# A change to a kernel

A Trainium2 kernel in raw Bass. Each change is traced through the code before it is run; then its result is given, and at the end why.

## The inputs

From the reference program:

~~~python
D_MODEL = 1024
BATCH = 1
SEQ = 256
DEPTH = 1
CHUNK = 64
NORM_EPS = 1e-5
SB_HEADS = 8
SB_HEAD_DIM = 64
SB_WIDTH = SB_HEADS * SB_HEAD_DIM
Q_BLOCK = 128
POOL_WINDOWS = (2, 4, 8, 16)
POOL_GROUPS = len(POOL_WINDOWS)
POOL_GROUP_DIM = 128
POOL_WIDTH = POOL_GROUPS * POOL_GROUP_DIM
MIX_WIDTH = SB_WIDTH + POOL_WIDTH
IN_PROJ_WIDTH = 3 * SB_WIDTH + POOL_WIDTH
N_EXPERTS = 32
TOP_K = 4
D_FF = D_MODEL
SWIGLU_LIMIT = 7.0
SWIGLU_ALPHA = 1.702
EXPERT_BLOCK = 256
kernel_name = "stickbreak_pool_hybrid_moe"
_drawn_inputs = setup_inputs
def setup_inputs(seed: int = 0) -> dict:
    key = jax.random.key(seed)
    ks = jax.random.split(key, 17)
    f32 = jnp.float32
    nrm = lambda k, shape, s: jax.random.normal(k, shape, f32) * s
    L = DEPTH
    return {
        "x": jax.random.normal(ks[0], (BATCH, SEQ, D_MODEL), f32),
        "norm1_g": 1.0 + nrm(ks[1], (L, D_MODEL), 0.02),
        "w_in": nrm(ks[2], (L, D_MODEL, IN_PROJ_WIDTH), D_MODEL ** -0.5),
        "sb_norm_g": 1.0 + nrm(ks[3], (L, SB_WIDTH), 0.02),
        "w_pool": nrm(ks[4], (L, POOL_GROUPS, POOL_GROUP_DIM, POOL_GROUP_DIM), POOL_GROUP_DIM ** -0.5),
        "pool_scale": 1.0 + nrm(ks[5], (L, POOL_GROUPS, POOL_GROUP_DIM), 0.02),
        "w_out": nrm(ks[6], (L, MIX_WIDTH, D_MODEL), MIX_WIDTH ** -0.5),
        "norm2_g": 1.0 + nrm(ks[7], (L, D_MODEL), 0.02),
        "w_router": nrm(ks[8], (L, D_MODEL, N_EXPERTS), D_MODEL ** -0.5),
        "b_router": nrm(ks[9], (L, N_EXPERTS), 0.01),
        "w_gate_up": nrm(ks[10], (L, N_EXPERTS, D_MODEL, 2 * D_FF), D_MODEL ** -0.5),
        "b_gate_up": nrm(ks[11], (L, N_EXPERTS, 2 * D_FF), 0.02),
        "w_down": nrm(ks[12], (L, N_EXPERTS, D_FF, D_MODEL), D_FF ** -0.5),
        "b_down": nrm(ks[13], (L, N_EXPERTS, D_MODEL), 0.02),
        "final_norm_g": 1.0 + nrm(ks[14], (D_MODEL,), 0.02),
    }
def setup_inputs(seed=0):
    import zlib
    import numpy as np
    out = dict(_drawn_inputs(seed))
    spreads = {}
    factors = {'b_router': 2.869, 'b_gate_up': 6.653, 'b_down': 7.547, 'final_norm_g': 2.869}
    for name, (base, spread) in spreads.items():
        noise = np.random.default_rng([zlib.crc32(name.encode()), seed]).standard_normal(out[name].shape)
        drawn = base * np.exp(spread * noise) if base else spread * noise
        out[name] = __import__('jax').numpy.asarray(drawn.astype(out[name].dtype))
    for name, factor in factors.items():
        out[name] = (out[name] * factor).astype(out[name].dtype)
    return out
~~~

## The kernel

This version passes the check below. Parts that the changes do not touch are left out, as marked.

~~~python
from contextlib import ExitStack
import concourse.bass as bass
from concourse import mybir
F32 = mybir.dt.float32
I32 = mybir.dt.int32
BF16 = mybir.dt.bfloat16
ALU = mybir.AluOpType
ACT = mybir.ActivationFunctionType
AX_X = mybir.AxisListType.X
P = 128
EPS = 1e-5
TOP_K = 4
# ... lines 13 to 15 left out
SLOTS = 64
SENTINEL = 2.0e38
TAKEN = 3.0e38
def build(nc, x, norm1_g, w_in, sb_norm_g, w_pool, pool_scale, w_out, norm2_g, w_router, b_router,
          w_gate_up, b_gate_up, w_down, b_down, final_norm_g, out):
    _, S, D = x.shape
    NIN = w_in.shape[2]
    _, NE, _, F2 = w_gate_up.shape
    F = F2 // 2
    SBW = sb_norm_g.shape[1]
    _, NG, GC, _ = w_pool.shape
    HD = 64
    TT = S // P
    KD = D // P
    KF = F // P
    NPAIR = SBW // P
    HALF = 512
    assert (S, D, F, NIN, NE, SBW, NG, GC) == (256, 1024, 1024, 2048, 32, 512, 4, 128)
    CHUNK = 2048
    RING = 16
    UP_CHUNKS = KD
    DOWN_CHUNKS = KF // 2
    PER_EXPERT = UP_CHUNKS + DOWN_CHUNKS
    BODY = 4
    FIRST = 8
    NLOOP = (NE - FIRST) // BODY
# ... lines 42 to 67 stand in the diff
    LAST_SINGLE = 40
    rows = {
        "wgu": w_gate_up.rearrange("l e d f -> (l e d) f"),
        "wd": w_down.rearrange("l e f d -> (l e f) d"),
        "bgu": b_gate_up.rearrange("l e (r c) -> (l e) r c", c=HALF),
    }
    with ExitStack() as ctx:
        def sb(name, shape, dt=F32):
            return ctx.enter_context(nc.sbuf_tensor(name, shape, dt))
        def sem(name):
            return ctx.enter_context(nc.semaphore(name))
# ... lines 79 to 94 left out
        def part(lo, n, a=None):
            v = area[:, lo:lo + n]
            return v if a is None else v.rearrange("p (a b) -> p a b", a=a)
# ... lines 98 to 107 left out
        xT = part(0, 1024, KD)
# ... lines 109 to 112 left out
        wide = sb("wide", [P, D])
# ... lines 114 to 125 left out
        wrouter = sb("wrouter", [P, KD, NE])
# ... lines 127 to 129 left out
        vecs = sb("vecs", [16, P])
        vecT = sb("vecT", [P, 24])
        ident = sb("ident", [P, P])
        masks = sb("masks", [P, 4 * P])
        negtri, negones, before, headmean = [masks[:, P * i:P * (i + 1)] for i in range(4)]
# ... lines 135 to 137 left out
        ones = sb("ones", [P, P], BF16)
        before_b = sb("before_b", [P, P], BF16)
# ... lines 140 to 146 stand in the diff
        edge = sb("edge", [P, NG, 16])
        gate = sb("gate", [P, TT, NE])
# ... lines 149 to 153 left out
        acc = ctx.enter_context(nc.psum_tensor("acc", [P, TT, D], F32))
        bank = [acc[:, b // 2, (b % 2) * HALF:(b % 2 + 1) * HALF] for b in range(4)]
# ... lines 156 to 158 left out
        def d_step(src, k):
            lo = (k // 2) * 2 * P
            return src[:, lo + k % 2:lo + 2 * P:2]
        BG, BU, BY, BM = bank[4], bank[5], bank[6], bank[7]
        x_in = [sem(f"x_in{i}") for i in range(TT)]
        vecs_in = [sem(f"vecs_in{i}") for i in range(4)]
# ... lines 165 to 173 stand in the diff
        chunks_used = sem("chunks_used")
        gain_ok = sem("gain_ok")
        row_c, sel_ok = sem("row_c"), sem("sel_ok")
        out_done = sem("out_done")
        consts, ones_c, pool_c, iota_f, edge_c = map(sem, ("consts", "ones_c", "pool_c", "iota_f", "edge_c"))
        vec_t, vec_c, g1_c = sem("vec_t"), sem("vec_c"), sem("g1_c")
        warm = sem("warm")
        ssq, rtd, rinv, xn_ok = map(sem, ("ssq", "rtd", "rinv", "xn_ok"))
        tr, tr_c, tr_a, wrouter_c = map(sem, ("tr", "tr_c", "tr_a", "wrouter_c"))
        qk_ok, v_ok, u_ok, wo_half = map(sem, ("qk_ok", "v_ok", "u_ok", "wo_half"))
        q_c, k_c, v_c, v2_c, u_c = map(sem, ("q_c", "k_c", "v_c", "v2_c", "u_c"))
        win_add, win_out, mix_ok = map(sem, ("win_add", "win_out", "mix_ok"))
        z_ok, t1, t2, t3, l_add, l_ok, zc_ok, a_exp, a_ok, o_ok, o_c, sq_ok, ms_ok = map(
            sem, ("z_ok", "t1", "t2", "t3", "l_add", "l_ok", "zc_ok", "a_exp", "a_ok", "o_ok", "o_c",
                  "sq_ok", "ms_ok"))
        hs_rt, hs_inv, sbn = map(sem, ("hs_rt", "hs_inv", "sbn"))
        pool_ok, poolT_ok = sem("pool_ok"), sem("poolT_ok")
        wo_ok, x2_ok = sem("wo_ok"), sem("x2_ok")
        lp_ok, lp_c, g0_ok, x0_ok = map(sem, ("lp_ok", "lp_c", "g0_ok", "x0_ok"))
        lg_ok, lg_c, mx, ntop, t8, mr, mask_ok, ex_ok, exm_ok, den, gate_ok = map(
            sem, ("lg_ok", "lg_c", "mx", "ntop", "t8", "mr", "mask_ok", "ex_ok", "exm_ok", "den",
                  "gate_ok"))
        maskb_ok, rank_ok, rank_c, cnt_m, flag_ok, gtab_ok, gT_ok, gT_c, bd_ok = map(
            sem, ("maskb_ok", "rank_ok", "rank_c", "cnt_m", "flag_ok", "gtab_ok", "gT_ok", "gT_c",
                  "bd_ok"))
        pick_ok, info_ok, info_c, scat_ok, ga_ok, gb_ok, xa_ok, xb_ok = map(
            sem, ("pick_ok", "info_ok", "info_c", "scat_ok", "ga_ok", "gb_ok", "xa_ok", "xb_ok"))
        gc_ok, uc_ok, sig_ok, t_ok, h_ok, hT_ok, hT_c, y_lo, y_hi, comb_ok = map(
            sem, ("gc_ok", "uc_ok", "sig_ok", "t_ok", "h_ok", "hT_ok", "hT_c",
                  "y_lo", "y_hi", "comb_ok"))
        n_up, n_y, n_acc = map(sem, ("n_up", "n_y", "n_acc"))
        pre_ok, gain_c, y30, y31, *last_in = map(
# ... lines 206 to 211 stand in the diff
            if slot >= RING:
                return part((slot - RING + 1) * CHUNK, 2 * CHUNK)
            return ring[:, slot * CHUNK:(slot + 2) * CHUNK]
# ... lines 215 to 220 stand in the diff
            lo = s * D + half * HALF
            return place(slot)[:, lo:lo + HALF]
        OUT_PARTS = [(0, 0, 0, HALF), (0, 1, HALF, HALF), (1, 2, 0, HALF), (1, 3, HALF, 2 * P),
# ... lines 224 to 229 stand in the diff
            for tt in range(TT):
                sp.dma_start(xres[:, tt, :], x[0, tt * P:(tt + 1) * P, :]).then_inc(x_in[tt], 16)
            for k in range(KD):
                sp.dma_start(w_qk[:, k, :], w_in[0, k * P:(k + 1) * P, 0:2 * SBW]).then_inc(
                    wqk_in[k], 16)
            for w, col, done in ((w_v, 2 * SBW, wv_in), (w_u, 3 * SBW, wu_in)):
# ... lines 236 to 262 stand in the diff
                    sp.wait_ge(qk_ok, 1)
                elif s == 4:
                    sp.wait_ge(v_ok, 1)
                elif s == 6:
                    sp.wait_ge(u_ok, 2)
                elif s == RING:
                    sp.wait_ge(z_ok, NPAIR)
                    sp.wait_ge(o_ok, NPAIR)
                    sp.wait_ge(pool_ok, 2)
                elif s == RING + 2:
                    sp.wait_ge(ms_ok, NPAIR)
                elif s in (8, 10):
                    sp.wait_ge(wo_half, 1 + (s - 8) // 2)
                elif s == 11:
# ... lines 277 to 301 stand in the diff
                        sp.wait_ge(chunks_used, last_use(m0 + c) + 1)
# ... lines 303 to 311 stand in the diff
                for r in range(BODY):
                    load_expert(i * BODY + (FIRST + BODY + r), r * PER_EXPERT)
            base = NE - BODY
            for r in range(2):
                load_expert(base + r, r * PER_EXPERT)
            base *= PER_EXPERT
            for r, c, m in LAST_LOADS:
                if m is None:
                    load_two(base // PER_EXPERT + 2 + r, c, RING + c - 4)
                elif m < LAST_SINGLE:
                    sp.wait_ge(chunks_used, base + m + 2 - RING)
                    load_two(base // PER_EXPERT + 2 + r, c, slot_of(m))
                else:
                    for n in range(2):
                        sp.wait_ge(chunks_used, base + m + n + 1 - RING)
                        src = rows_of(NE - 1, c + n, 1)
                        dst = place(slot_of(m) + n).rearrange("p (s f) -> p s f", s=src.shape[1])
                        sp.dma_start(dst, src).then_inc(
                            last_in[(m - LAST_SINGLE) // 2] if n else chunk_in[slot_of(m) // 2], 16)
            sp.wait_ge(fin, 1)
            sp.dma_start(out[0, 0:P, :], xn[:, 0, :]).then_inc(out_done, 16)
            sp.wait_ge(fin, 2)
            sp.dma_start(out[0, P:2 * P, HALF:D], xn[:, 1, HALF:D]).then_inc(out_done, 16)
            sp.wait_ge(out_done, 48)
        @block.gpsimd
        def _(pool):
            g = nc.gpsimd
            g.memset(ident[:], 0.0).then_inc(pool_c, 1)
# ... lines 340 to 361 left out
            for gr in range(NG):
                pool.wait_ge(u_c, gr // 2 + 1)
                src = uT[:, gr, :]
                for lev in range(gr + 1):
# ... lines 366 to 370 left out
                    dst = win[lev % 2]
# ... lines 372 to 374 left out
                    src = dst
        @block.scalar
        def _(act):
            a = nc.scalar
            for i, (src, lo, n) in enumerate(((norm1_g, 0, 8), (sb_norm_g, 8, 4),
                                              (pool_scale, 12, 4))):
                v = src[0, :, :] if len(src.shape) == 3 else src.rearrange("l (r c) -> (l r) c", c=P)
                act.dma_start(vecs[lo:lo + n, :], v).then_inc(vecs_in[i], 16)
# ... lines 383 to 400 left out
            act.dma_start(wrouter[:].rearrange("p (c s) e -> p c s e", s=2), w_router[0].rearrange(
                "(c p s) e -> p c s e", p=P, s=2)).then_inc(
# ... lines 403 to 412 stand in the diff
            for b in range(2):
                a.activation(qkT[:, 2 * b:2 * b + 2, :],
# ... lines 415 to 478 left out
            a.activation(stat[:, 6:7], stat[:, 4:5], ACT.Sqrt, scale=1.0 / D, bias=epsc[:]).then_inc(rtd, 1)
# ... lines 480 to 483 left out
            a.activation(stat[:, 9:10], stat[:, 5:6], ACT.Copy, scale=1.0 / D, bias=EPS).then_inc(ssq, 1)
# ... lines 485 to 488 left out
            a.activation(xn[:, 1, HALF:D], xres[:, 1, HALF:D], ACT.Square,
                         accum_out=stat[:, 8:9]).then_inc(ssq, 1)
            act.wait_ge(ssq, 6)
            a.activation(stat[:, 7:8], stat[:, 8:9], ACT.Sqrt, scale=1.0 / D,
                         bias=stat[:, 9:10]).then_inc(rtd, 1)
            for tt in range(TT):
# ... lines 495 to 500 stand in the diff
                for c in range(2):
                    act.wait_ge(gain_ok, c + 1)
                    a.activation(fgrow[:, c * HALF:(c + 1) * HALF], (BY, BU)[c][:], ACT.Copy).then_inc(
# ... lines 504 to 507 left out
            def fast_hidden(e, dst=hidT):
                act.wait_ge(hT_ok, e + 1)
                a.activation(dst, BG[:].rearrange("p (j t) -> p j t", j=4), ACT.Copy).then_inc(hT_c, 1)
            def rows_out(used, r):
                act.wait_ge(chunks_used, used)
                lo = (r % 2) * SLOTS
                a.activation(ypair[lo:lo + SLOTS, 0:HALF], BY[0:SLOTS, :], ACT.Copy).then_inc(y_lo, 1)
            def fast_expert(e, r, gains=False):
                fast_sigmoid(e)
                if gains:
                    last_gains()
# ... lines 519 to 525 stand in the diff
                            act.wait_ge(gc_ok, n)
                            a.activation(BG[:], gatec, ACT.Sigmoid, scale=ALPHA).then_inc(sig_ok, 1)
                            act.wait_ge(hT_ok, n)
                            a.activation(hidT_all[:, 4 * hf:4 * hf + 4, :],
# ... lines 530 to 535 stand in the diff
                fast_sigmoid(0)
                fast_hidden(0)
# ... lines 538 to 544 stand in the diff
                    for r in range(2):
                        fast_expert(q * 2 + (2 + r), r)
# ... lines 547 to 554 left out
                act.wait_ge(chunks_used, NE * PER_EXPERT - DOWN_CHUNKS)
                a.activation(ylast(0, 0), BY[0:SLOTS, :], ACT.Copy).then_inc(y30, 1)
                act.wait_ge(chunks_used, NE * PER_EXPERT)
                a.activation(ylast(1, 0), BM[0:SLOTS, :], ACT.Copy).then_inc(y31, 1)
            for tt in range(TT):
# ... lines 560 to 565 left out
                a.activation(stat[:, 10 + tt:11 + tt], stat[:, 8 + tt:9 + tt], ACT.Sqrt,
                             scale=1.0 / D, bias=epsc[:]).then_inc(frt, 1)
# ... lines 568 to 571 left out
            act.dma_start(out[0, P:2 * P, 0:HALF], xn[:, 1, 0:HALF]).then_inc(out_done, 16)
        @block.vector
        def _(dve):
# ... lines 575 to 787 left out
            def gathered(q, p, kh, ready, done, src=BM):
                dve.wait_ge(ready, q + 1)
                v.tensor_tensor(xT[:, 4 * kh:4 * kh + 4, :],
                                src[:].rearrange("p (k t) -> p k t", k=4),
                                G2[:, 4 * kh:4 * kh + 4].unsqueeze(2).to_broadcast([P, 4, P]),
                                ALU.mult).then_inc(done, 1)
# ... lines 794 to 805 left out
            def gathered_first(k, n, src, ready, nth, done):
                dve.wait_ge(ready, nth)
                lo = k % 4 * P
                v.tensor_tensor(xT[:, k:k + n, :],
                                src[:, lo:lo + n * P].rearrange("p (k t) -> p k t", k=n),
                                G2[:, k:k + n].unsqueeze(2).to_broadcast([P, n, P]),
                                ALU.mult).then_inc(done, 1)
# ... lines 813 to 823 left out
            for tt in range(TT):
                v.tensor_scalar(gate[:, tt, :], exm[:, tt, :], stat[:, 14 + tt:15 + tt], None,
# ... lines 826 to 828 left out
            for tt in range(TT):
                v.tensor_copy(gtab[:, tt, 0:NE // 2, 0:2],
# ... lines 831 to 837 stand in the diff
                dve.wait_ge(ready[0], ready[1])
                v.tensor_scalar(gatec, gbank[:], LIMIT, None, ALU.min).then_inc(gc, 1)
                if before_up is not None:
# ... lines 841 to 845 left out
                                       op1=ALU.mult).then_inc(tm, 1)
                dve.wait_ge(tm, n)
                dve.wait_ge(sg, n)
                v.tensor_tensor(upc, upc, BG[:], ALU.mult).then_inc(hh, 1)
            def add_x2():
                dve.wait_ge(bd_ok, 1)
                for tt in range(TT):
                    for hf in range(2):
                        b = bank[2 * tt + hf]
                        v.tensor_tensor(b, b, xres[:, tt, hf * HALF:(hf + 1) * HALF], ALU.add).then_inc(
                            pre_ok, 1)
            def rows_out(e, r, used=None):
                dve.wait_ge(chunks_used, (e + 1) * PER_EXPERT if used is None else used)
                lo = (r % 2) * SLOTS
                v.tensor_copy(ypair[lo:lo + SLOTS, HALF:D], BY[SLOTS:P, :]).then_inc(y_hi, 1)
# ... lines 861 to 890 left out
            def last_pair():
# ... lines 892 to 896 left out
                dve.wait_ge(chunks_used, used + DOWN_CHUNKS)
                v.tensor_copy(ylast(0, 1), BY[SLOTS:P, :]).then_inc(y30, 1)
                dve.wait_ge(chunks_used, used + 2 * DOWN_CHUNKS)
                v.tensor_copy(ylast(1, 1), BM[SLOTS:P, :]).then_inc(y31, 1)
            def first_pair():
                pick_rows(1)
                swiglu(1, (chunks_used, UP_CHUNKS), BG, BU, gc_ok, uc_ok, sig_ok, t_ok, h_ok)
                scatter_matrix(0, 0)
# ... lines 905 to 910 stand in the diff
                rows_out(0, 0, 2 * UP_CHUNKS + DOWN_CHUNKS)
                gathered(1, 1, 0, ga_ok, xa_ok)
                scatter_matrix(1, 1, False)
                add_x2()
                rows_out(1, 1)
                gathered(1, 1, 1, gb_ok, xb_ok)
            def fast_pair(q, p):
# ... lines 918 to 923 left out
                swiglu(2 * q + 2, (chunks_used, q * (2 * PER_EXPERT) + (PER_EXPERT + UP_CHUNKS)), BG, BU, gc_ok, uc_ok, sig_ok, t_ok, h_ok)
                choose_bias(2 * q + 2)
                gathered(q + 1, 1 - p, 0, ga_ok, xa_ok)
# ... lines 927 to 932 stand in the diff
                                    ALU.mult).then_inc(diag_ok, 1)
                for tt in range(TT):
                    for dst, lo, n in ((many[0], 0, 4), (many[1], 4, 2), (many[2], 6, 2)):
                        kh, k = lo // 4, lo % 4
                        dve.wait_ge(tr, 10 + 2 * tt + kh)
                        v.tensor_tensor(
                            dst[:, :, tt * P:(tt + 1) * P],
                            bank[4 + 2 * tt + kh][:, k * P:(k + n) * P].rearrange("p (k t) -> p k t", k=n),
                            G2[:, lo:lo + n].unsqueeze(2).to_broadcast([P, n, P]),
                            ALU.mult).then_inc(tr_c, 1)
                dve.wait_ge(bd_ok, 1)
                for tt in range(TT):
                    for hf in range(2):
                        rows = xres[:, tt, hf * HALF:(hf + 1) * HALF]
                        v.tensor_tensor(rows, rows, bank[2 * tt + hf], ALU.add).then_inc(n_acc, 1)
                with dve.Fori(0, NE) as e:
                    for tt in range(TT):
                        for hf in range(2):
                            swiglu(e * 4 + (2 * tt + hf + 1), (n_up, e * 2 + (tt + 1)), bank[hf],
# ... lines 952 to 957 left out
                        for hf in range(2):
                            v.scalar_tensor_tensor(
                                out=xres[:, tt, hf * HALF:(hf + 1) * HALF], in0=bank[5 + hf][:],
                                scalar=gate[:, tt, bass.ds(e, 1)],
                                in1=xres[:, tt, hf * HALF:(hf + 1) * HALF], op0=ALU.mult,
                                op1=ALU.add).then_inc(n_acc, 1)
                dve.wait_ge(n_acc, 4 * NE + 4)
                for tt in range(TT):
                    v.tensor_copy(acc[:, tt, :], xres[:, tt, :]).then_inc(sum_ok, 1)
# ... lines 967 to 973 stand in the diff
                fast_pair(1, 1)
                with dve.Fori(0, NE // BODY - 2) as i:
# ... lines 976 to 985 left out
            v.tensor_tensor(xres[:, 1, 0:HALF], bank[2], fgrow[:, 0:HALF], ALU.mult).then_inc(fmul, 1)
# ... lines 987 to 990 left out
            v.scalar_tensor_tensor(out=xn[:, 1, HALF:D], in0=bank[3], scalar=stat[:, 11:12],
                                   in1=fgrow[:, HALF:D], op0=ALU.mult, op1=ALU.mult).then_inc(fin, 1)
        @block.tensor
        def _(pe):
            t = nc.tensor
            def mm(o, l, r, start=False, stop=False):
                return t.matmul(o, l, r, start=start, stop=stop, skip_group_check=True)
# ... lines 998 to 1005 left out
            t.transpose(bank[0][:, 0:16], vecs[:], ident[0:16, 0:16]).then_inc(vec_t, 1)
# ... lines 1007 to 1022 left out
            for k in range(KD):
# ... lines 1024 to 1029 left out
                for c in range(8):
                    m = mm(bank[c // 2][:, (c % 2) * S:(c % 2 + 1) * S],
                           w_qk[:, k, c * P:(c + 1) * P], hT[:, k, :],
                           start=(k == 0 and c % 2 == 0), stop=(k == KD - 1 and c % 2 == 1))
            m.then_inc(qk_ok, 1)
            def project_v(steps):
# ... lines 1036 to 1043 stand in the diff
                if k == KD - 1:
# ... lines 1045 to 1052 stand in the diff
                               start=(k == 0 and c % 2 == 0), stop=(k == KD - 1 and c % 2 == 1))
                if k == KD - 1:
# ... lines 1055 to 1092 left out
            def map_pooled(b):
                if b == 0:
                    pe.wait_ge(wpool_in, 16)
                for g in (2 * b, 2 * b + 1):
                    pe.wait_ge(mix_ok, g + 1)
                    m = mm(bank[6 + b][:, (g % 2) * S:(g % 2 + 1) * S], wpool[:, g, :],
# ... lines 1099 to 1106 stand in the diff
                else:
                    pe.wait_ge(sbn, r + 1)
                for tt, b, lo, w in OUT_PARTS[n:n + parts]:
                    m = mm(bank[b][:, 0:w], mixT[r][:, tt * P:(tt + 1) * P], w_o[:, k, lo:lo + w],
# ... lines 1111 to 1195 left out
            logits((6, 7)).then_inc(lg_ok, 1)
# ... lines 1197 to 1206 left out
            mm(bank[2][:, 2 * NE:3 * NE], ones[:], mask_b[:, 1, :], stop=True).then_inc(rank_ok, 1)
# ... lines 1208 to 1212 left out
            def gather(q, kh, free, done):
# ... lines 1214 to 1221 left out
                m.then_inc(done, 1)
            def gather_first(lo, n, dst, done, used=0):
                for k in range(lo, lo + n):
                    for tt in range(TT):
# ... lines 1226 to 1228 left out
                        if used and k == lo and tt == 0:
                            m.then_inc(chunks_used, used)
                m.then_inc(done, 1)
            add_bias(BU, 64)
            pe.wait_ge(pickr_ok, 1)
            gather_first(0, 1, BM, g0_ok)
# ... lines 1235 to 1248 stand in the diff
                    pe.wait_ge(chunk_in[slot // 2], i * between + 16 * loads_of(m, False))
                return slot
            ring_at = {(r, c + n): m if m is None else m + n for r, c, m in LAST_LOADS for n in range(2)}
            def last_slot(r, c):
                m = ring_at[r, c]
                if m is None:
                    pair = (RING + c - 4) // 2
                    pe.wait_ge(chunk_in[pair], 16 * (signals(pair) + 1))
# ... lines 1257 to 1260 left out
                return chunk_wait(NLOOP - 1, m, False)
# ... lines 1262 to 1273 left out
            def up_step(i, n, body0, k, cols, banks=(BG, BU)):
                slot = chunk_wait(i, n, body0)
                for gu, b in enumerate(banks):
                    for hf in range(2):
                        m = mm(b[hf * SLOTS:(hf + 1) * SLOTS, :], xT[:, k, cols],
                               up_w(slot, gu, hf), stop=(k == KD - 1))
                return m
            pe.wait_ge(x0_ok, 1)
            for k in range(EARLY):
# ... lines 1283 to 1291 stand in the diff
            def turn_hidden(e):
                pe.wait_ge(h_ok, e + 1)
                for j in range(4):
                    m = t.transpose(BG[:, j * P:(j + 1) * P], upc[:, j::4], ident[:])
                m.then_inc(hT_ok, 1)
            def first_pair():
                first = [slice(0, SLOTS), slice(SLOTS, 2 * SLOTS)]
                gather_first(2, 2, bank[1], ga_ok, EARLY)
                pe.wait_ge(x0_ok, 2)
                for k in range(EARLY, KD):
# ... lines 1302 to 1310 left out
                    up_step(0, k, True, k, first[0]).then_inc(chunks_used, 1)
# ... lines 1312 to 1314 left out
                for k in range(KD):
# ... lines 1316 to 1324 left out
                    up_step(0, UP_CHUNKS + k, True, k, first[1], bank[0:2]).then_inc(chunks_used, 1)
                pe.wait_ge(hT_c, 1)
                for c in range(DOWN_CHUNKS):
                    if c == 2:
                        turn_hidden(1)
                    down_step(c, chunk_wait(0, 2 * UP_CHUNKS + c, True))
                pe.wait_ge(uc_ok, 2)
                pe.wait_ge(gT_c, 1)
# ... lines 1333 to 1337 left out
                for c in range(DOWN_CHUNKS):
                    if c == 2:
                        gather(1, 1, xa_ok, gb_ok)
                    down_step(c, chunk_wait(0, 2 * UP_CHUNKS + DOWN_CHUNKS + c, True), hid1)
            def down_step(c, slot, src=hidT, dst=BY):
                for s in range(2):
                    f = 2 * c + s
                    half, j = f // 4, f % 4
# ... lines 1346 to 1374 left out
            def last_pair():
                e = NE - 2
                def up(r):
                    for k in range(KD):
                        slot = last_slot(r, k)
# ... lines 1380 to 1410 left out
            def fast_expert(i, r, q, p, body0, last=False):
# ... lines 1412 to 1422 left out
                for k in range(KD):
                    if second and k == 4:
                        pe.wait_ge(xb_ok, q + 1)
                    up_step(i, m0 + k, body0, k, cols).then_inc(chunks_used, 1)
# ... lines 1427 to 1445 left out
                for c in range(DOWN_CHUNKS):
                    down_step(c, chunk_wait(i, m0 + UP_CHUNKS + c, body0))
# ... lines 1448 to 1460 left out
            with pe.Else():
                turn_gates()
                pe.wait_ge(gT_c, 1)
# ... lines 1464 to 1474 left out
                def all_tokens(i, r, first, last=False):
                    e = r if first else i * BODY + (FIRST + r)
# ... lines 1477 to 1483 stand in the diff
                    for tt in range(TT):
                        for b in range(4):
                            lo = 64 * (b // 2)
                            col = SLOTS * (b % 2)
                            m = mm(bank[b][:], sel[lo:lo + 64, col:col + 1].to_broadcast([64, P]),
                                   bias[lo:lo + 64, :], start=True)
                            if used and tt == 0 and b == 0:
                                m.then_inc(chunks_used, used)
                        for k in range(KD):
                            slot = at(k)
# ... lines 1494 to 1497 left out
                        m.then_inc(n_up, 1)
# ... lines 1499 to 1508 left out
                        for f in range(KF):
                            slot = at(UP_CHUNKS + f // 2)
# ... lines 1511 to 1542 left out
~~~

## The check

Each version is built for the chip and then run in the instruction-level simulator with its race detector on. The run must end, and the outputs must be finite and agree with the reference within bounds. A version can fail by a data race, a semaphore race, a deadlock, NaN or inf, wrong values, a read of memory that it has not written, or a refusal by the build. The simulator fills memory that was never written with NaN and refuses most reads of bytes that still belong to an earlier tile.

## Change 1, to the kernel above

~~~diff
--- before.py
+++ after.py
@@ -42,26 +42,31 @@
     PER_BODY = BODY * PER_EXPERT
     EXTRA = 6
     PLACES = RING + EXTRA
-    ORDER = [*range(12, 16), *range(0, 8), *range(RING, RING + 4), *range(8, 12), RING + 4, RING + 5]
-    FIRST_PLACES = [ORDER[n % PLACES] for n in range(FIRST * PER_EXPERT)]
-    NEXT_SLOT = next(p for p in ORDER[FIRST * PER_EXPERT % PLACES:] if p < RING)
+    FRONT, LATE = [12, 13, 14, 15, 0, 1], [RING + 4, RING + 5]
+    BACK = [*range(2, 8), *range(RING, RING + 4), *range(8, 12)]
+    ONCE, SIXTH, ONCE_PLACE = 7, 6, PLACES
+    FIRST_PLACES = FRONT + [RING + 5, ONCE_PLACE] + BACK + LATE
+    FIRST_ROUND = len(FIRST_PLACES)
+    FIRST_PLACES += [(FRONT + BACK + LATE)[n % PLACES] for n in range(FIRST * PER_EXPERT - FIRST_ROUND)]
+    NEXT_SLOT = BACK[0]
+    assert len(FIRST_PLACES) == FIRST * PER_EXPERT and FIRST_PLACES[-1] == FRONT[-1]
     assert PER_BODY % RING == 0 and UP_CHUNKS == 8 and DOWN_CHUNKS == 4
     assert PLACES % 2 == 0 and NEXT_SLOT % 2 == 0 and FIRST % BODY == 0
     def slot_of(n, first=False):
         return FIRST_PLACES[n] if first else (NEXT_SLOT + n) % RING
-    SPLIT = (18, 20, 22)
+    SINGLE = (20, 21, 22, 23, 24, 25)
     FIRST_PAIR = [(r, c) for r in range(2) for c in range(UP_CHUNKS)]
     FIRST_PAIR += [(r, UP_CHUNKS + c) for r in range(2) for c in range(DOWN_CHUNKS)]
-    def signals(pair):
-        return sum(1 + (n in SPLIT) for n in range(0, FIRST * PER_EXPERT, 2)
-                   if slot_of(n, True) // 2 == pair)
+    def signals(pair, chunks=FIRST * PER_EXPERT):
+        return sum(FIRST_PLACES[n] // 2 == pair for n in range(chunks)
+                   if n not in (SIXTH, ONCE) and (n in SINGLE or n % 2 == 0))
     def loads_of(n, first):
         if first:
-            return sum(1 + (m in SPLIT) for m in range(n % PLACES & ~1, n + 1, PLACES))
+            return signals(FIRST_PLACES[n] // 2, (n | 1) + 1)
         return signals(slot_of(n) // 2) + n // RING + 1
-    def last_use(n):
-        return max(m for m in range(FIRST * PER_EXPERT)
-                   if slot_of(m, True) // 2 == slot_of(n) // 2)
+    def last_use(n, first=False):
+        return max(m for m in range(n if first else FIRST * PER_EXPERT)
+                   if slot_of(m, True) // 2 == slot_of(n, first) // 2)
     LAST_LOADS = [(0, c, 24 + c) for c in range(0, 8, 2)]
     LAST_LOADS += [(1, c, 32 + c if c < 4 else None) for c in range(0, 8, 2)]
     LAST_LOADS += [(r, 8 + c, 36 + 4 * r + c) for r in range(2) for c in (0, 2)]
@@ -140,7 +145,7 @@
         mask_b = sb("mask_b", [P, TT, NE], BF16)
         scat = [masks[:, 2 * P:4 * P], wrouter[:].rearrange("p k e -> p (k e)")]
         pick0 = scat[0].rearrange("p (a b) -> p a b", a=TT)
-        gateT, fg = scat[1][:, 0:P], vecs[0:8, :]
+        gateT, bdown, fg = xT[:, 0:2, :], wrouter[:].rearrange("p k e -> p (k e)"), vecs[0:8, :]
         many = [part(0, 4 * S, 4), masks[:].rearrange("p (a b) -> p a b", a=2),
                 small.rearrange("p (a b) -> p a b", a=2)]
         iota = sb("iota", [P, S])
@@ -165,9 +170,8 @@
         wpool_in, wrouter_in, brow_in, bdown_in, fg_in = map(
             sem, ("wpool_in", "wrouter_in", "brow_in", "bdown_in", "fg_in"))
         wqk_in = [sem(f"wqk_in{i}") for i in range(8)]
-        wv_in = [sem(f"wv_in{i}") for i in range(2)]
-        wu_in = [sem(f"wu_in{i}") for i in range(2)]
-        wout_in = [sem(f"wout_in{i}") for i in range(4)]
+        wv_in, wu_in, wout_in = sem("wv_in"), sem("wu_in"), sem("wout_in")
+        six_in, once_in, swap_in = map(sem, ("six_in", "once_in", "swap_in"))
         chunk_in = [sem(f"chunk_in{i}") for i in range(PLACES // 2)]
         pickr_ok, diag_ok, lg_s = map(sem, ("pickr_ok", "diag_ok", "lg_s"))
         bias_in = sem("bias_in")
@@ -206,6 +210,8 @@
             sem, ("pre_ok", "gain_c", "y30", "y31", "last_in0", "last_in1"))
         sum_ok, fsq, frt, finv, fmul, fin, fin_a = map(
             sem, ("sum_ok", "fsq", "frt", "finv", "fmul", "fin", "fin_a"))
+        def once_half(gu):
+            return wide[:] if gu == 0 else part(1024, 1024)
         def pair_place(slot):
             if slot >= RING + 4:
                 return late[:]
@@ -215,6 +221,8 @@
         def place(slot):
             return pair_place(slot & ~1)[:, (slot % 2) * CHUNK:(slot % 2 + 1) * CHUNK]
         def up_w(slot, gu, half):
+            if slot == ONCE_PLACE:
+                return once_half(gu)[:, half * HALF:(half + 1) * HALF]
             lo = gu * F + half * HALF
             return place(slot)[:, lo:lo + HALF]
         def down_w(slot, s, half):
@@ -224,6 +232,13 @@
                      (1, 7, HALF + 2 * P, 2 * P)]
         def head_rms(j):
             return xn[:, 0, S * j:S * (j + 1)]
+        def rows_of(e, c, n):
+            if c < UP_CHUNKS:
+                src = rows["wgu"][bass.ds(e * D + (c // 2) * 2 * P, 2 * P), :]
+                return src.rearrange("(p s) f -> p s f", s=2)[:, c % 2:c % 2 + n, :]
+            c -= UP_CHUNKS
+            src = rows["wd"][bass.ds(e * F + (c // 2) * 4 * P, 4 * P), :]
+            return src.rearrange("(p s) f -> p s f", s=4)[:, 2 * (c % 2):2 * (c % 2) + 2 * n, :]
         block = ctx.enter_context(nc.Block())
         @block.sync
         def _(sp):
@@ -236,27 +251,23 @@
                 for c in range(2):
                     sp.dma_start(w[:, 4 * c:4 * c + 4, :],
                                  w_in[0, c * HALF:(c + 1) * HALF, col:col + SBW].rearrange(
-                                     "(k p) n -> p k n", p=P)).then_inc(done[c], 16)
+                                     "(k p) n -> p k n", p=P)).then_inc(done, 16)
             for c in range(4):
                 row = WO_ROWS[c] * P
                 sp.dma_start(w_o[:, 2 * c:2 * c + 2, :],
                              w_out[0, row:row + 2 * P, :].rearrange("(s p) n -> p s n", s=2)
-                             ).then_inc(wout_in[c], 16)
-            def rows_of(e, c, n):
-                if c < UP_CHUNKS:
-                    src = rows["wgu"][bass.ds(e * D + (c // 2) * 2 * P, 2 * P), :]
-                    return src.rearrange("(p s) f -> p s f", s=2)[:, c % 2:c % 2 + n, :]
-                c -= UP_CHUNKS
-                src = rows["wd"][bass.ds(e * F + (c // 2) * 4 * P, 4 * P), :]
-                return src.rearrange("(p s) f -> p s f", s=4)[:, 2 * (c % 2):2 * (c % 2) + 2 * n, :]
+                             ).then_inc(wout_in, 16)
             def load_two(e, c, s):
                 src = rows_of(e, c, 2)
                 dst = pair_place(s).rearrange("p (s f) -> p s f", s=src.shape[1])
                 sp.dma_start(dst, src).then_inc(chunk_in[s // 2], 16)
-            def load_one(e, c, s):
+            def load_one(e, c, s, done=None):
                 src = rows_of(e, c, 1)
                 dst = place(s).rearrange("p (s f) -> p s f", s=src.shape[1])
-                sp.dma_start(dst, src).then_inc(chunk_in[s // 2], 16)
+                sp.dma_start(dst, src).then_inc(chunk_in[s // 2] if done is None else done, 16)
+            def load_once(gu):
+                sp.dma_start(once_half(gu).unsqueeze(1),
+                             rows_of(*FIRST_PAIR[ONCE], 1)[:, :, gu * F:(gu + 1) * F]).then_inc(once_in, 16)
             def free_first(n):
                 s = slot_of(n, True)
                 if 0 <= s < 4:
@@ -277,25 +288,30 @@
                     sp.wait_ge(wo_ok, 4)
                 elif s == RING + 4:
                     sp.wait_ge(ssq, 6)
-            def first_expert(r):
-                for n in range(r * PER_EXPERT, (r + 1) * PER_EXPERT, 2):
-                    e, c = FIRST_PAIR[n] if r < 2 else (r, n - r * PER_EXPERT)
-                    s = slot_of(n, True)
-                    if n in SPLIT:
-                        for h in range(2):
-                            if n >= PLACES:
-                                sp.wait_ge(chunks_used, n + h + 1 - PLACES)
-                            elif s + h == RING + 5:
-                                continue
-                            else:
-                                free_first(n + h)
-                            load_one(e, c + h, s + h)
-                        continue
-                    if n < PLACES:
-                        free_first(n)
-                    else:
-                        sp.wait_ge(chunks_used, n + 2 - PLACES)
-                    load_two(e, c, s)
+            def chunk(n):
+                return FIRST_PAIR[n] if n < 2 * PER_EXPERT else (n // PER_EXPERT, n % PER_EXPERT)
+            def first_loads():
+                load_one(*chunk(SIXTH), RING + 5, six_in)
+                for n in (0, 2, 4, *range(8, 20, 2)):
+                    free_first(n)
+                    load_two(*chunk(n), slot_of(n, True))
+                load_once(0)
+                for n in (20, 21, 22):
+                    free_first(n)
+                    load_one(*chunk(n), slot_of(n, True))
+                sp.wait_ge(lg_ok, 2)
+                load_once(1)
+                for n in (24, 25):
+                    sp.wait_ge(chunks_used, n - FIRST_ROUND + 1)
+                    load_one(*chunk(n), slot_of(n, True))
+                for n in (26, 28):
+                    sp.wait_ge(chunks_used, last_use(n, True) + 1)
+                    load_two(*chunk(n), slot_of(n, True))
+                sp.wait_ge(chunks_used, SIXTH + 1)
+                load_one(*chunk(23), RING + 5)
+                for n in range(30, FIRST * PER_EXPERT, 2):
+                    sp.wait_ge(chunks_used, last_use(n, True) + 1)
+                    load_two(*chunk(n), slot_of(n, True))
             def load_expert(e, m0, round0=False):
                 for c in range(0, PER_EXPERT, 2):
                     if round0 and m0 + c < RING:
@@ -303,9 +319,7 @@
                     else:
                         sp.wait_ge(chunks_used, e * PER_EXPERT + (c + 1) - (RING - 1))
                     load_two(e, c, slot_of(m0 + c))
-            load_one(*FIRST_PAIR[PLACES - 1], RING + 5)
-            for r in range(FIRST):
-                first_expert(r)
+            first_loads()
             for r in range(BODY):
                 load_expert(FIRST + r, r * PER_EXPERT, True)
             with sp.Fori(0, NLOOP - 2) as i:
@@ -403,10 +417,6 @@
                 wrouter_in, 16)
             act.dma_start(brow[:], b_router.broadcast_to([P, NE])).then_inc(brow_in, 16)
             for r in range(4):
-                lo = HALF * (r % 2)
-                act.dma_start(wide[32 * r:32 * (r + 1), lo:lo + HALF], b_down[0][:, lo:lo + HALF]).then_inc(
-                    bdown_in, 16)
-            for r in range(4):
                 act.dma_start(bias[32 * r:32 * (r + 1), :], rows["bgu"][:, r, :]).then_inc(bias_in, 16)
             act.dma_start(fg, final_norm_g.rearrange("(r c) -> r c", c=P)).then_inc(fg_in, 16)
             act.wait_ge(qk_ok, 1)
@@ -495,6 +505,10 @@
                 act.wait_ge(ntop, tt + 1)
                 a.activation(ex[:, tt, :], lg[:, tt, 0:NE], ACT.Exp,
                              bias=negtop[:, tt:tt + 1]).then_inc(ex_ok, 1)
+            act.wait_ge(lg_ok, 2)
+            for r in range(4):
+                act.dma_start(bdown[32 * r:32 * (r + 1), :], b_down[0][:, 2 * P * r:2 * P * (r + 1)]).then_inc(
+                    bdown_in, 16)
             act.wait_ge(flag_ok, 2)
             crowded = act.value_load(flag[0:1, 0:1], min_val=0, max_val=1)
             def last_gains():
@@ -519,7 +533,7 @@
                 fast_hidden(e)
                 rows_out((e + 1) * PER_EXPERT, r)
             with act.If(crowded):
-                with act.Fori(0, NE) as e:
+                def many_expert(e):
                     for tt in range(TT):
                         for hf in range(2):
                             n = e * 4 + (2 * tt + hf + 1)
@@ -530,6 +544,16 @@
                                          BG[:].rearrange("p (j t) -> p j t", j=4),
                                          ACT.Copy).then_inc(hT_c, 1)
                             act.wait_ge(hT_c, n)
+                def swap(n):
+                    act.dma_start(place(RING + 4).rearrange("p (s f) -> p s f", s=1 if n == ONCE else 2),
+                                  rows_of(*FIRST_PAIR[n], 1)).then_inc(swap_in, 16)
+                act.wait_ge(chunk_in[(RING + 4) // 2], 16)
+                swap(ONCE)
+                many_expert(0)
+                act.wait_ge(n_up, 2)
+                swap(22)
+                with act.Fori(1, NE) as e:
+                    many_expert(e)
                 last_gains()
                 a.activation(stat[:, 15:16], epsc[:], ACT.Sqrt).then_inc(warm, 1)
             with act.Else():
@@ -538,7 +562,6 @@
                 act.wait_ge(hT_c, 1)
                 fast_sigmoid(1)
                 fast_hidden(1, hid1)
-                act.wait_ge(bd_ok, 1)
                 rows_out(2 * UP_CHUNKS + DOWN_CHUNKS, 0)
                 rows_out(2 * PER_EXPERT, 1)
                 with act.Fori(0, NE // 2 - 3) as q:
@@ -831,7 +854,7 @@
                               gate[:, tt, :].rearrange("p (q r) -> p q r", r=2)).then_inc(gtab_ok, 1)
             def gate_rows():
                 dve.wait_ge(gT_ok, 1)
-                v.tensor_copy(gateT, bank[3][:, 0:P]).then_inc(gT_c, 1)
+                v.tensor_copy(gateT, bank[3][:, 0:S].rearrange("p (a b) -> p a b", a=TT)).then_inc(gT_c, 1)
             dve.wait_ge(flag_ok, 2)
             crowded = dve.value_load(flag[0:1, 0:1], min_val=0, max_val=1)
             def swiglu(n, ready, gbank, ubank, gc, uc, sg, tm, hh, before_up=None):
@@ -905,6 +928,8 @@
                 dve.wait_ge(scat_ok, 1)
                 take_info(1)
                 scale_rows(1)
+                dve.wait_ge(chunks_used, UP_CHUNKS + 2)
+                gate_rows()
                 swiglu(2, (chunks_used, 2 * UP_CHUNKS), bank[0], bank[1], gc_ok, uc_ok, sig_ok, t_ok, h_ok)
                 choose_bias(2)
                 dve.wait_ge(bd_ok, 1)
@@ -927,6 +952,7 @@
                 gathered(q + 1, 1 - p, 1, gb_ok, xb_ok)
                 rows_out(2 * q + 1, 1)
             with dve.If(crowded):
+                dve.wait_ge(once_in, 32)
                 gate_rows()
                 for tt in range(TT):
                     v.tensor_scalar(diag[tt], ident[:], stat[:, 6 + tt:7 + tt], None,
@@ -967,7 +993,6 @@
             with dve.Else():
                 gathered_first(2, 2, bank[1], ga_ok, 1, xa_ok)
                 choose_bias(1)
-                gate_rows()
                 gathered_first(4, 2, BY, g0_ok, 3, x0_ok)
                 gathered_first(6, 2, bank[0], gb_ok, 1, xb_ok)
                 first_pair()
@@ -1036,8 +1061,8 @@
                 for k in steps:
                     if k == 0:
                         pe.wait_ge(vec_c, 2)
-                    if k % 4 == 0:
-                        pe.wait_ge(wv_in[k // 4], 16)
+                    if k == 0:
+                        pe.wait_ge(wv_in, 32)
                     for tt in range(TT):
                         m = mm(bank[4 + tt][:], hT[:, k, tt * P:(tt + 1) * P], w_v[:, k, :],
                                start=(k == 0), stop=(k == KD - 1))
@@ -1045,8 +1070,8 @@
                     m.then_inc(v_ok, 1)
             def project_u(b, steps=range(KD)):
                 for k in steps:
-                    if b == 0 and k % 4 == 0:
-                        pe.wait_ge(wu_in[k // 4], 16)
+                    if b == 0 and k == 0:
+                        pe.wait_ge(wu_in, 32)
                     for c in (2 * b, 2 * b + 1):
                         m = mm(bank[6 + b][:, (c % 2) * S:(c % 2 + 1) * S],
                                w_u[:, k, c * P:(c + 1) * P], hT[:, k, :],
@@ -1099,8 +1124,8 @@
                            uT[:, g, 16:16 + S], start=(g % 2 == 0), stop=(g % 2 == 1))
                 m.then_inc(pool_ok, 1)
             def output(n, k, parts):
-                if k % 2 == 0:
-                    pe.wait_ge(wout_in[k // 2], 16)
+                if k == 0:
+                    pe.wait_ge(wout_in, 64)
                 r = WO_ROWS[k // 2] + k % 2
                 if r >= 4:
                     pe.wait_ge(poolT_ok, r - 3)
@@ -1235,14 +1260,18 @@
             gather_first(1, 1, bank[0], g0_ok)
             def add_b_down():
                 pe.wait_ge(bdown_in, 64)
-                for r in range(4):
+                for n, (tt, r) in enumerate(((0, 0), (0, 2), (1, 1), (1, 3), (1, 0), (1, 2), (0, 1), (0, 3))):
                     rows = slice(32 * r, 32 * (r + 1))
-                    m = mm(bank[r], gateT[rows, :], wide[rows, HALF * (r % 2):HALF * (r % 2 + 1)],
-                           start=True)
+                    m = mm(acc[:, tt, 2 * P * r:2 * P * (r + 1)], gateT[rows, tt, :], bdown[rows, :],
+                           start=(n < 4))
                 m.then_inc(bd_ok, 1)
             def chunk_wait(i, m, first):
                 slot = slot_of(m, first)
-                if first:
+                if first and m == SIXTH:
+                    pe.wait_ge(six_in, 16)
+                elif first and m == ONCE:
+                    pe.wait_ge(once_in, 32)
+                elif first:
                     pe.wait_ge(chunk_in[slot // 2], 16 * loads_of(m, True))
                 else:
                     between = 16 * (PER_BODY // RING)
@@ -1283,9 +1312,10 @@
                 up_step(0, k, True, k, slice(0, SLOTS))
             def turn_gates():
                 pe.wait_ge(gate_ok, 2)
-                for r in range(4):
-                    m = mm(bank[3][32 * r:32 * (r + 1), 0:P], gate[:, r // 2, :], ident[:], start=True,
-                           stop=True)
+                for tt in range(TT):
+                    for r in range(4):
+                        m = mm(bank[3][32 * r:32 * (r + 1), tt * P:(tt + 1) * P], gate[:, tt, :], ident[:],
+                               start=(tt == 0), stop=(tt == TT - 1))
                 m.then_inc(gT_ok, 1)
             pe.wait_ge(flag_ok, 1)
             roomy = pe.value_load(flag[0:1, 1:2], min_val=0, max_val=1)
@@ -1477,7 +1507,14 @@
                     m0 = r * PER_EXPERT
                     def at(c):
                         if first and r < 2:
-                            return chunk_wait(i, FIRST_PAIR.index((r, c)), True)
+                            n = FIRST_PAIR.index((r, c))
+                            if n == ONCE:
+                                pe.wait_ge(swap_in, 16)
+                                return RING + 4
+                            slot = chunk_wait(i, n, True)
+                            if n == 22:
+                                pe.wait_ge(swap_in, 32)
+                            return slot
                         return last_slot(r - 2, c) if last else chunk_wait(i, m0 + c, first)
                     used = (0, UP_CHUNKS, 2 * PER_EXPERT - UP_CHUNKS)[r] if first and r < 3 else PER_EXPERT
                     pe.wait_ge(sel_ok, e + 1)
~~~

### Trace

1. Hunks in order.
- Place tables: FIRST_PLACES, NEXT_SLOT, SINGLE, signals, loads_of, last_use.
- `gateT` moves to `xT[:, 0:2, :]`; `bdown` is a view of `wrouter`.
- Semaphores: wv/wu/wout are merged; six_in, once_in, swap_in are new.
- `once_half`, and a branch for it in `up_w`. `rows_of` is moved out.
- SP: `first_loads` replaces `first_expert`.
- ACT: b_down DMAs move after `lg_ok`; the crowded branch gains `swap`; one `bd_ok` wait is dropped.
- DVE: `gate_rows` copies 256 columns and, on the fast path, moves into `first_pair`; the crowded branch waits for `once_in`.
- PE: merged waits, eight bias matmuls, `turn_gates` over both tiles, and `at(c)`.

2. Places by hand.
- n0–5 → 12,13,14,15,0,1; n6 → 21; n7 → 22.
- n8–13 → 2..7; n14–17 → 16..19; n18–21 → 8..11; n22 → 20; n23 → 21. FIRST_ROUND is 24.
- Then a cycle of 22: n24–29 → FRONT, n30–35 → 2..7, n36–39 → 16..19, n40–43 → 8..11, n44–45 → 20,21.
- n90–95 → FRONT, so the last is 1 and the assert holds. NEXT_SLOT is 2, which is even, and slots 2..15,0,1 follow.
- Index 22//2 = 11 would exceed the 11 `chunk_in` semaphores. `signals` leaves out n6 and n7, and `chunk_wait` takes both before indexing, so it is never used.

3. Counts.
- n0: signals(6, 2) = 1, wait 16. n20/21: pair 5 gives 2, wait 32. n22/23: pair 10 gives 2, wait 32.
- n24/25: pair 6 counts n0, n24, n25, wait 48. n26: n2 and n26, wait 32.
- After the first 96 chunks, pair 1 has n8,30,52,74 = 4, so m=0 waits 80. Pair 6 has 0,24,25,46,68,90 = 6.
- The last pair's pair 8 has 14,36,58,80 = 4, plus 1.

Every wait that covers two outstanding DMAs asks for the sum of both, so no partial count stands for one of them. The Trainium skill's DMA page warns of exactly that.

4. Does SP free each place first?
- Chunk 6 goes to slot 21 with no wait, where the old opening load also went.
- n18 (slots 8,9) takes the wo_half 1 wait, n20 wo_half 2, n21 wo_ok 4, n22 ssq 6.
- n24 waits 1, n25 waits 2; n26: last_use 3, wait 4; n28: wait 6.
- n23 goes to slot 21 after `chunks_used` 7, that is after chunk 6.
- n30 waits 10; n36 waits 16; n40 waits 20; n42 waits 22; n44 waits 24; n46 waits 26.
- For round 0, m=0: last_use 75, wait 76.

Each wait is past the last reader of the pair.

5. Can this stall? Chunk 22 waits for 32 and so for n23, which is behind waits of 1, 2, 4, 6, 7. Expert 0's eight up chunks sit in 12–15, 0, 1, 21 and `once_half`, all loaded before any `chunks_used` wait. The count reaches 8 without n23. `load_once(1)` waits for `lg_ok` 2; the visible increment is `logits((6, 7)).then_inc(lg_ok, 1)`, and the first one would be in lines left out.

6. Chunk 7's data. `rows_of(0, 7, 1)[:, :, gu*F:(gu+1)*F]` is [128,1,1024], and each half is [128,1024] unsqueezed. `up_w` takes 512 columns of half gu. PE waits `once_in` 32, both halves. `wide` held b_down from the start before, so it is free early. Bytes 1024–2048 of `area` are loaded after the logits; their other users are left out. The extra places begin at 2048 and xT ends at 1024.

7. ACT's dropped `bd_ok` wait: what did it guard? If `ypair` lies over `wide`, it guarded b_down. Now `wide` holds chunk 7's gate half, read by count 8, while `rows_out` waits 20. b_down is in `wrouter`, which ACT's copy does not touch. DVE still waits `bd_ok` before its own `rows_out`.

8. `bdown` over `wrouter`: 8·32 = 256 columns, four groups of 32 partitions by 256. The DMA waits for `lg_ok` 2, after the router matmuls. `scat[1]` is the same memory; `scatter_matrix(1, 1, False)` comes after `dve.wait_ge(bd_ok, 1)`. The old `gateT` was there and is gone.

9. `gateT` in xT rows 0 and 1. DVE waits `UP_CHUNKS + 2` = 10: expert 1's k=0 and k=1 increment 9 and 10, and expert 0 is done. The next writer, `gathered(1, 1, 0, ...)`, follows `bd_ok`. PE waits `gT_c` after expert 0's down steps, and DVE reaches `gate_rows` before `swiglu(2)`, which feeds PE's h_ok 2 and uc_ok 2. The order closes without a cycle, provided `gT_ok` was raised. The old `gate_rows` came before the third `x0_ok`, that of `gathered_first(4, 2, BY, g0_ok, 3, x0_ok)`, so PE's unchanged call of `turn_gates` is before PE's wait for that. Whether another PE write reaches bank 3 before the later copy is in lines left out; the printed ones write banks 0, 1 and 4 up.

10. `turn_gates`: output [32,128] in quadrant r, columns tt·128. Start at tt=0 clears the bank's bits in that quadrant; tt=1 without start finds columns 128–255 clear and overwrites. The PSUM page gives this rule. Nothing accumulates twice.

11. Bias matmuls: (0,0) bank 0, (0,2) bank 1, (1,1) bank 2, (1,3) bank 3 with start; then (1,0) bank 2, (1,2) bank 3, (0,1) bank 0, (0,3) bank 1 on the other 256 columns, bits clear, so they overwrite. Values are complete: r covers columns 256r, tt both tiles. Are two row tiles in one bank at once? The PSUM page names this hazard. The order puts a matmul to another bank between each such pair; bank 2's row tiles 1 and 0 are two apart, and the third and fifth could still overlap slightly on silicon. That stays a risk, not shown to be checked between two PE writes.

12. Crowded path. `swap(ONCE)` waits chunk_in[10] 16, from n22 alone, since n23 needs `chunks_used` 7, which comes only at expert 1's +8. PE waits swap_in 16 for c=7. After n_up 2, `swap(22)` restores [128,2,1024], and PE waits 32. SP's waits 1..7 are met by 8. `many[0]` overlaps `gateT`; it is written after tr 10, and PE's order of bias and transposes there is left out.

13. Merged waits: wv 32, wu 32, wout 64 equal the DMAs issued (2, 2, 4). They are at k=0, which for v and u is the start step. The start of `output` is in lines left out, but a first k of 0 fits. Two fewer semaphores are used overall.

14. Weighing. No fault is reached. The doubtful places are step 11's row tiles, bank 3's longer life, and the unseen users of `area` 1024–2048. The riskiest new access is DVE's write of `gateT` into xT, closed by `dve.wait_ge(chunks_used, UP_CHUNKS + 2)` before it and `dve.wait_ge(bd_ok, 1)` after. The forecast is a pass.

Verdict before the run: it passes the check (chance of passing: 75 in 100).

### Result

The version failed with a data race.

~~~text
PsumBankConflict: PSUM bank conflict (core 0): PE WRITE(acc) and the earlier PE WRITE(acc) both use PSUM bank 2, partitions 0-31, and nothing orders them: the earlier instruction is PE instruction #413 and engine PE is only synchronized with PE instructions through #390. PSUM collision: two Tensor Engine matmuls from different row tiles (stationary operands at SBUF partitions 32 and 0, tiling mode 32x128) write the same PSUM bank quadrant (partitions 0-127 and 0-127) without ordering. The PE array runs different row tiles of one tiling mode concurrently; on trn2 this is NRT error 1004 (PSUM_COLLISION) at 4 or more fp32 columns per matmul and silently wrong sums at 1-2 columns.
Prior Instruction I-2096 :  PE Matmult out=[dt.float32@acc_set+1280:[[2048, 128], [1, 256]]] in=[dt.float32@wrouter_set+8192:[[256, 32], [1, 256]], dt.float32@area_set+327808:[[10240, 32], [1, 128]]] start_tensor_calc=True stop_tensor_calc=False tile_size=(32, 128) tile_position=(32, 0) 
Current Instruction I-2098 :  PE Matmult out=[dt.float32@acc_set+1024:[[2048, 128], [1, 256]]] in=[dt.float32@wrouter_set:[[256, 32], [1, 256]], dt.float32@area_set+128:[[10240, 32], [1, 128]]] start_tensor_calc=False stop_tensor_calc=False tile_size=(32, 128) tile_position=(0, 0) 
~~~

## Trying a fix

Step 11 found it: I-2096 is its third matmul `(1, 1)`, row tile 32, and I-2098 its fifth `(1, 0)`, row tile 0, both in bank 2. Interleaving is no wait. Banks 3, 0 and 1 repeat the slip; one completion wait between the two fours orders all pairs.

~~~diff
--- before.py
+++ after.py
@@ -172,5 +172,5 @@
         wqk_in = [sem(f"wqk_in{i}") for i in range(8)]
         wv_in, wu_in, wout_in = sem("wv_in"), sem("wu_in"), sem("wout_in")
-        six_in, once_in, swap_in = map(sem, ("six_in", "once_in", "swap_in"))
+        six_in, once_in, swap_in, bd_half = map(sem, ("six_in", "once_in", "swap_in", "bd_half"))
         chunk_in = [sem(f"chunk_in{i}") for i in range(PLACES // 2)]
         pickr_ok, diag_ok, lg_s = map(sem, ("pickr_ok", "diag_ok", "lg_s"))
@@ -1265,4 +1265,7 @@
                     m = mm(acc[:, tt, 2 * P * r:2 * P * (r + 1)], gateT[rows, tt, :], bdown[rows, :],
                            start=(n < 4))
+                    if n == 3:
+                        m.then_inc(bd_half, 1)
+                        pe.wait_ge(bd_half, 1)
                 m.then_inc(bd_ok, 1)
             def chunk_wait(i, m, first):
~~~

The fourth matmul's completion raises `bd_half`, and matmuls complete in order, so the fifth starts with all four first writes done. Each later four touches a bank once. `bd_ok` keeps its count of 1. One semaphore is added where the change had saved two, and PE waits only on itself, so no cycle forms. The remaining risk is a fault hidden behind this one, in bank 3's longer life or the crowded path's left-out lines. Chance of passing: 77 in 100.

The patched version passed the check.

The pass confirms that one wait between the fours removes the conflict; the patched version was not run on a chip. The patch cures the fault: the fifth matmul now waits for the fourth's completion. It gives up the overlap between the first four matmuls and the last four and keeps the rest of the change. Bank 3's longer life brought no failure in this run, which does not show which branch of `crowded` it took.

## Why change 1 failed

The rule is the PSUM page's: matmuls from different row tiles must not write one bank at the same time, and software must keep them apart. Before the change `mm(bank[r], ...)` gave each bank a single row tile, so four matmuls with no wait between them were safe.

The hazard is real on a chip: for two such writes at once the PSUM page measured error 1004 at four or more columns, and these are 256 wide.

The trace in hindsight. Step 11 reached the pair and let it go. It called the pair "a risk, not shown to be checked between two PE writes" and treated the interposed matmul to another bank as near enough to an order. The failing loop has no wait, and only its last `m` increments. The Trainium skill's tensor page puts concurrent row tiles about 4 ns apart, so one matmul in between does not make the later write wait for the earlier one to finish. Its "on silicon" also implied that only the chip cared.

Step 14 then said "No fault is reached", against step 11's own text, and called DVE's write of `gateT` into xT the riskiest new access. The unordered pair was riskier, and it is what failed. Two slips had no part in the failure. Step 4's "Each wait is past the last reader of the pair" is false for n24: its wait for 1 covers chunk 0 in slot 12, not chunk 1 in slot 13 of the same pair, which suffices because `load_one` writes slot 12 alone. Step 6's "Bytes 1024–2048" are fp32 columns of `area`, as `part(1024, 1024)` counts elements. The patched version adds the order that step 11 should have asked for.

To carry over. When a change makes matmuls from different row tiles of one tiling mode write the same partitions of one PSUM bank, look between each such pair for a wait by PE from which the completion of the earlier matmul follows, directly or through another engine that waited for it, or for an explicit drain; neither program order nor a matmul to another bank between them serves.
